# A change to a kernel

A Trainium2 kernel in raw Bass. Each change is traced through the code before it is run; then its result is given, and at the end why.

## The inputs

From the reference program:

~~~python
D_MODEL = 1024
BATCH = 1
SEQ = 256
DEPTH = 1
D_MIX = D_MODEL
HEAD_DIM = 64
D_ATTN = D_MIX // 2
D_CONV = D_MIX - D_ATTN
N_HEADS = D_ATTN // HEAD_DIM
N_KV = 2
HPG = N_HEADS // N_KV
KV_DIM = N_KV * HEAD_DIM
N_MIX_GROUPS = D_MIX // HEAD_DIM
CONV_WIDTH = 3
CMP_LEN = 32
CMP_STRIDE = 16
CMP_HIDDEN = 256
SLC_LEN = 64
N_SELECT = 16
WINDOW = 512
Q_BLOCK = 128
N_BUCKETS = 32
MAX_DISTANCE = 128
N_GROUPS = 8
EXPERTS_PER_GROUP = 8
N_EXPERTS = N_GROUPS * EXPERTS_PER_GROUP
TOP_K = 2
D_EXPERT = D_MODEL // 2
MOE_BLOCK = 128
FORCED_SCORE = 1e4
EPS = 1e-6
N_IN = D_ATTN + 6 * KV_DIM + 3 * N_HEADS + 3 * D_CONV
DEPTH_2 = 2
GRID_W = 64
CTX_LEN = 256
FOURIER_HEADS = 4
FOURIER_HEAD_DIM = D_MODEL // 8
FOURIER_WIDTH = FOURIER_HEADS * FOURIER_HEAD_DIM
N_Q_HEADS = (D_MODEL // 2) // HEAD_DIM
N_KV_HEADS = 2
GQA_GROUP = N_Q_HEADS // N_KV_HEADS
ATTN_WIDTH = N_Q_HEADS * HEAD_DIM
KV_WIDTH = N_KV_HEADS * HEAD_DIM
Q_END = FOURIER_WIDTH + ATTN_WIDTH
WINDOW_2 = 128
def setup_inputs(seed=0):
    out = dict(first_inputs(seed))
    for name, value in second_inputs(seed + 1).items():
        if name != "x":
            out[name + "_2"] = value
    return out
def setup_inputs(seed=0):
    import zlib
    import numpy as np
    out = dict(_drawn_inputs(seed))
    spreads = {}
    factors = {'b_ada': 3.81,
     'norm1_w': 5.698,
     'q_norm_w': 8.0,
     'k_norm_w': 8.0,
     'cmp_pos_k': 8.0,
     'cmp_pos_v': 3.447,
     'out_norm_w': 7.807,
     'norm2_w': 8.0,
     'b_group': 8.0,
     'b_expert': 8.0,
     'ctx_2': 3.863,
     'norm_mix_g_2': 10.471,
     'norm_ffn_g_2': 9.528,
     'attn_sink_2': 8.0,
     'ada_b_2': 2.675,
     'pool_scale_2': 5.573}
    for name, (base, spread) in spreads.items():
        noise = np.random.default_rng([zlib.crc32(name.encode()), seed]).standard_normal(out[name].shape)
        drawn = base * np.exp(spread * noise) if base else spread * noise
        out[name] = jnp.asarray(drawn.astype(out[name].dtype))
    for name, factor in factors.items():
        out[name] = (out[name] * factor).astype(out[name].dtype)
    return out
~~~

## The kernel

This version passes the check below. Parts that the changes do not touch are left out, as marked.

~~~python
import math
from contextlib import ExitStack
import numpy as np
import concourse.bass as bass
from concourse import mybir
F32 = mybir.dt.float32
F32R = mybir.dt.float32r
I32 = mybir.dt.int32
ACT = mybir.ActivationFunctionType
ALU = mybir.AluOpType
AX = mybir.AxisListType
P = 128
T = 256
NT = T // P
D = 1024
KD = D // P
HD = 64
NH = 8
NKV = 2
PAIRS = NH // NKV
EPS = 1e-6
NEG = -1.0e30
SCALE = HD ** -0.5
# ... lines 24 to 55 left out
for _n, _w in [("ident", 128), ("tri", 128), ("ones", 128), ("bd", 128), ("sel", 512), ("iota", SLOTS), ("rev", 8),
# ... lines 57 to 78 left out
MIX_CUTS = (0, 512, 1024, 1280)
class Chain:
    def __init__(self, eng, sem):
        self.eng, self.sem, self.n, self.i = eng, sem, 0, None
    def __call__(self, ins):
        ins.then_inc(self.sem, 1)
        self.n += 1
        at = self.n if self.i is None else self.i * self.per + (self.before + self.n)
        self.eng.wait_ge(self.sem, at)
    def enter(self, i, per):
        self.before, self.n, self.i, self.per = self.n, 0, i, per
# ... lines 90 to 92 left out
def build(nc, A, out):
    with ExitStack() as ctx:
# ... lines 95 to 106 left out
        sem = lambda n: ctx.enter_context(nc.semaphore(n))
        modcol = sb("modcol", [P, 3, 32])
        cw2 = sb("cw2", [P, 2, 2, HD])
# ... lines 110 to 118 left out
        x = sb("x", [P, NT, D])
        xn = sb("xn", [P, NT, D])
        hT = sb("hT", [P, KD, T])
        mixT = sb("mixT", [P, KD, T])
        gB = sb("gB", [P, D])
# ... lines 124 to 128 left out
        ringR, hTR, mixTR, arenaR = (parts(*a) for a in (
            ("ring", [P, NS, CHUNK]), ("hT", [P, KD * T]), ("mixT", [P, KD * T]), ("arena", [P, ARENA])))
        ps = ctx.enter_context(nc.psum_tensor("ps", [P, 8, 512], F32))
# ... lines 132 to 148 left out
        ident, ones, tri = C("ident"), C("ones"), C("tri")
# ... lines 150 to 198 left out
        XeT = mixT[:, :, 0:P]
        gsil = take(FE)
        hexp = gsil
        SGT = prod[:, 0:T]
        heT = prod[:, T:T + FE].rearrange("p (f s) -> p f s", f=FE // P)
        Ye = take(D)
        wrA = Ye[:, 256:256 + KD * 72].rearrange("p (k n) -> p k n", k=KD)
        before8 = prod[:, 384:448].rearrange("p (i j) -> p i j", i=8)
        above, equal = (prod[:, n:n + 128].rearrange("p (t i j) -> p t i j", t=NT, i=8) for n in (128, 256))
        assert at[0] <= 5120
        side = (arena[:, 5120:5120 + CHUNK], modrow[:, 512:512 + CHUNK])
        rk = hTf
        at[0] = 5120
        conb = take(NCONB)
        at[0] = 5120 + CHUNK
        ctx_in = take(NT * D).rearrange("p (t d) -> p t d", t=NT)
        at[0] = 0
        u2 = take(1024).rearrange("p (t n) -> p t n", t=NT)
        T1 = take(2048).rearrange("p (h c n) -> p h c n", h=4, c=2)
        q2 = take(1024).rearrange("p (t n) -> p t n", t=NT)
# ... lines 219 to 225 stand in the diff
        PT2 = xnf.rearrange("p (a n) -> p a n", a=4)
        ctxT = ctx_in.rearrange("p t d -> p (t d)").rearrange("p (k t) -> p k t", k=KD)
        sinkB = small[:, 186:194]
        nM2, s1, s2, se = (small[:, 196 + 4 * n:200 + 4 * n] for n in range(4))
        M3 = small[:, 136:184].rearrange("p (i t h m) -> p i t h m", i=PAIRS, t=NT, h=2)
        cexc, cssc = small[:, 216:218], small[:, 218:220]
        AcolC, BcolC = small[:, 220:228], small[:, 228:236]
        warm = small[:, 236:237]
        rs1 = small[:, 240:244]
        gs = arena[:, 0:1024].rearrange("p (b n) -> p b n", b=4)
        hid = arena[:, 1024:2048].rearrange("p (b n) -> p b n", b=4)
        gL = arenaR[:, 1024:2048].rearrange("p (b n) -> p b n", b=4)
        gH = arenaR[:, 2048:3072].rearrange("p (b n) -> p b n", b=4)
        hH, hL = mixTR, hTR
        rowB = arena[:, 3072:3072 + D]
        poolw = arena[:, 4096:4096 + 2048].rearrange("p (k n) -> p k n", k=KD)
        slot = lambda n, r=ring: r[:, (RMO + n) % NS, :]
        w13, w13L = ((slot(2, r), slot(0, r)) for r in (ring, ringR))
        w13H = (slot(-2, ringR), slot(-1, ringR))
        w2, w2L = ((slot(3, r)[:, 0:2 * D], slot(1, r)[:, 0:2 * D]) for r in (ring, ringR))
        w2H = (slot(3, ringR)[:, 2 * D:4 * D], slot(1, ringR)[:, 2 * D:4 * D])
        def CB(n):
            return conb[:, CONB[n][0]:CONB[n][1]]
        loaded = [sem(f"ring_loaded{s}") for s in range(NS)]
        ring_used = sem("ring_used")
        con_in, x_in, bias_in, bias2_in, tab_in, misc_in, btab_out, out_done = map(
            sem, ["con_in", "x_in", "bias_in", "bias2_in", "tab_in", "misc_in", "btab_out", "out_done"])
        zeroed, cond_ready = sem("zeroed"), sem("cond_ready")
        chainD, chainD2, chainA = sem("chain_dve"), sem("chain_dve2"), sem("chain_act")
        ada_ev, col_tr, col_ev = map(sem, ["ada_ev", "col_tr", "col_ev"])
        nrm_sq, nrm_xn, nrm_tr, nrm_hT = map(sem, ["nrm_sq", "nrm_xn", "nrm_tr", "nrm_hT"])
        x_new, mod_ready = sem("x_new"), sem("mod_ready")
        y_first = sem("y_first")
        win_act, win_dve, q_first = map(sem, ["win_act", "win_dve", "q_first"])
        cv_sq, cv_sum, cv_sd, cv_y, cv_mix = map(sem, ["cv_sq", "cv_sum", "cv_sd", "cv_y", "cv_mix"])
        blk_ready, hid_act, hidT_tr, hidT_ev, kc_mm, kc_n, kc_tr, kc_ready = map(
            sem, ["blk_ready", "hid_act", "hidT_tr", "hidT_ev", "kc_mm", "kc_n", "kc_tr",
                  "kc_ready"])
        tabr_mm, tabr_ev = sem("tabr_mm"), sem("tabr_ev")
        head_ss, head_sd, k_n, k_tr, k_ready = map(sem, ["head_ss", "head_sd", "k_n", "k_tr", "k_ready"])
        q_normed = sem("q_normed")
        a_qn, a_qtr, a_qT, a_s, a_w, a_M, a_E, a_T, a_Ps, a_Pw, a_O, a_done = map(
            sem, ["a_qn", "a_qtr", "a_qT", "a_s", "a_w", "a_M", "a_E", "a_T", "a_Ps", "a_Pw", "a_O", "a_done"])
        at_n, at_tr, at_mix = map(sem, ["at_n", "at_tr", "at_mix"])
        g_mm, g_ev = sem("g_mm"), sem("g_ev")
        lg_mm, lg_gx, lg_ex, lg_mask, lg_rank, xT_tr, xT_ev, ov_ready = map(
            sem, ["lg_mm", "lg_gx", "lg_ex", "lg_mask", "lg_rank", "xT_tr", "xT_ev", "ov_ready"])
        block2_in, context_in, row_in = sem("block2_in"), sem("context_in"), sem("row_in")
        cx_mod, cx_sd, cx_tr, cx_T = map(sem, ["cx_mod", "cx_sd", "cx_tr", "cx_T"])
        side_in = [sem(f"side_in{n}") for n in range(2)]
# ... lines 276 to 283 stand in the diff
        pool_in = sem("pool_in")
        p_tr, p_T, p_y = sem("p_tr"), sem("p_T"), sem("p_y")
        class Signals:
            def __init__(self, name):
                (self.sel, self.tok, self.tokT, self.silu, self.hid, self.tr, self.trT, self.yc, self.out) = (
                    sem(f"{name}_{n}") for n in ("sel", "tok", "tokT", "silu", "hid", "tr", "trT", "yc", "out"))
            def units(self, eng, i, n):
                if i is None:
                    aside = sum(u < n for u in SIDE)
                    if aside:
                        eng.wait_ge(side_used, aside)
                    eng.wait_ge(self.used, NS + RE + n - aside)
                else:
                    eng.wait_ge(self.used, i * UNITS + (self.before + n))
            def th(self, i, per=1, n=1, ahead=0):
                from_0 = ahead + (1 if i is not None and self.used is ring_used else 0)
                return per * from_0 + n if i is None else i * per + (per * from_0 + n)
        first, later = Signals("first"), Signals("later")
        ov_loaded = [sem(f"ov_loaded{s}") for s in range(NS)]
        ov_used = sem("ov_used")
        first.loaded, first.used, first.before = loaded, ring_used, NS + RE + UNITS - 2
        later.loaded, later.used, later.before = ov_loaded, ov_used, NS
# ... lines 306 to 315 left out
        def _(sp):
# ... lines 317 to 323 left out
            front = {n: (A["w_ada"][c], CHUNK) for c, n in enumerate(RA)}
            front.update({n: span(A["w_in"], IN_CUTS[c], IN_CUTS[c + 1]) for c, n in enumerate(RW)})
# ... lines 326 to 332 left out
            for n in range(UNITS):
                src = A[("w1", "w3", "w2")[n // 4]][0:1, n % 4].rearrange("q p n -> p (q n)")
                if n == SIDE[0]:
                    sp.wait_ge(a_done, PAIRS)
                    sp.dma_start(side[0], src).then_inc(side_in[0], 16)
                elif n == SIDE[1]:
# ... lines 339 to 342 left out
                    sp.dma_start(rk, span(A["mix_in"], MIX_CUTS[2], MIX_CUTS[3])[0]).then_inc(context_in, 16)
# ... lines 344 to 370 left out
            load(RM, *span(A["mix_in"], MIX_CUTS[2], MIX_CUTS[3]))
            load(RM + 1, *span(A["mix_in"], MIX_CUTS[1], MIX_CUTS[2]))
            load(RM + 3, A["ada_w_2"][12], CHUNK)
            load(RM + 4, *span(A["mix_in"], MIX_CUTS[0], MIX_CUTS[1]))
# ... lines 375 to 378 left out
            for c in range(2):
                load(RMO + c, A["mix_out"][c], CHUNK)
# ... lines 381 to 404 left out
            for n, (t, a) in enumerate(((0, 0), (0, 512), (1, 0), (1, 512))):
# ... lines 406 to 417 left out
        def _(act):
# ... lines 419 to 428 left out
            def norm(u, ready):
# ... lines 430 to 432 left out
                for t in range(NT):
                    act.wait_ge(*ready(t))
                    link(nc.scalar.activation(xn[:, t, :], x[:, t, :], ACT.Square, accum_out=ss[:, t:t + 1]))
                    nc.scalar.activation(sd2[:, t:t + 1], ss[:, t:t + 1], ACT.Sqrt, scale=1.0 / D, bias=epsc
# ... lines 437 to 476 left out
            nc.scalar.activation(sd24[0:NC, 0:2], SS[0:NC, 0:2], ACT.Sqrt, scale=1.0 / HD,
# ... lines 478 to 485 left out
            nc.scalar.activation(sq, ps[:, 0:2, :].rearrange("p b n -> p (b n)"), ACT.Sqrt, scale=1.0 / HD,
                                 bias=epsc).then_inc(cv_sd, 1)
            act.wait_ge(head_ss, 2)
            nc.scalar.activation(sd24[:, 16:24], SS[:, 16:24], ACT.Sqrt, scale=1.0 / HD, bias=epsc).then_inc(head_sd, 1)
            for t in range(NT):
# ... lines 491 to 496 left out
                nc.scalar.activation(sd24[:, 8 * t:8 * t + 8], SS[:, 8 * t:8 * t + 8], ACT.Sqrt, scale=1.0 / HD,
                                     bias=epsc).then_inc(head_sd, 1)
            for f in range(4):
                last = nc.scalar.activation(mixT[:, 4 + f, :], cT[:, f, :], ACT.Copy, scale=V("outn")[:, 4 + f:5 + f])
            last.then_inc(cv_sd, 1)
            q5 = q.rearrange("p t (h i d) -> p t h i d", h=2, d=HD)
# ... lines 503 to 516 left out
            for u in range(PAIRS):
                if u + 1 < PAIRS:
                    queries(u + 1)
                for b in range(2):
                    act.wait_ge(a_M, 2 * u + b + 1)
                    for h in range(2):
                        for ii, (lo, hi) in enumerate([(0, 256), (256, 384)]):
                            last = nc.scalar.activation(L[:, 2 * b + h, lo:hi], L[:, 2 * b + h, lo:hi], ACT.Exp,
                                                        bias=nM[:, h, 1 + b, ii:ii + 1], accum_out=SM[:, h, 1 + b, ii:ii + 1])
                    if b == 0:
                        for h in range(2):
                            for ii, lo in enumerate([C1, C0]):
# ... lines 529 to 533 left out
            act.wait_ge(a_done, PAIRS)
            act.dma_start(ctx_in, A["ctx"].rearrange("(t p) d -> p t d", p=P)).then_inc(context_in, 16)
            act.wait_ge(head_ss, 5)
            nc.scalar.activation(sd24[:, 0:16], SS[:, 0:16], ACT.Sqrt, scale=1.0 / HD, bias=epsc).then_inc(head_sd, 1)
# ... lines 538 to 546 left out
            nc.scalar.activation(cexc, cssc, ACT.Sqrt, scale=1.0 / D, bias=epsc).then_inc(cx_sd, 1)
            nc.scalar.activation(warm, epsc, ACT.Sqrt)
            for t in range(NT):
                act.wait_ge(x_new, t + 1)
                link(nc.scalar.activation(xn[:, t, :], x[:, t, :], ACT.Square, accum_out=ss[:, t:t + 1]))
                nc.scalar.activation(sd2[:, t:t + 1], ss[:, t:t + 1], ACT.Sqrt, scale=1.0 / D, bias=epsc
# ... lines 553 to 577 left out
            nc.scalar.activation(kvc.rearrange("p t n -> p (t n)"), ps[:, 1, :], ACT.Copy).then_inc(cx_T, 1)
# ... lines 579 to 592 left out
            for t in range(NT):
                act.wait_ge(first.out, NT * (E // QD - 1) + t + 1)
                link(nc.scalar.activation(xn[:, t, :], y[:, t, :], ACT.Square, accum_out=ss[:, t:t + 1]))
                nc.scalar.activation(sd2[:, t:t + 1], ss[:, t:t + 1], ACT.Sqrt, scale=1.0 / D, bias=epsc
# ... lines 597 to 602 left out
            nc.scalar.activation(kv2.rearrange("p t n -> p (t n)"), ps[:, 0, :], ACT.Copy).then_inc(m_ev, 1)
            done(act, RM + 1)
            nc.scalar.activation(q2.rearrange("p t n -> p (t n)"), flat(6, 8), ACT.Copy).then_inc(m_ev, 1)
            q52 = q2.rearrange("p t (h i d) -> p t h i d", h=2, d=HD)
            def queries2(u):
                if u:
                    act.wait_ge(b_qtr, u)
                nc.scalar.activation(qn2, q52[:, :, :, u:u + 1, :].rearrange("p t h i d -> p t h (i d)"), ACT.Copy,
                                     scale=SCALE).then_inc(b_qn, 1)
            def exponentials2(n):
                u, t = n // 2, n % 2
                act.wait_ge(b_M, n + 1)
                for h in range(2):
                    a = 2 * t + h
                    nc.scalar.activation(L2[:, a, 0:256], L2[:, a, 0:256], ACT.Exp, bias=nM2[:, a:a + 1],
                                         accum_out=s1[:, a:a + 1])
# ... lines 619 to 621 left out
                last.then_inc(b_E, 1)
            def copied2(n):
                act.wait_ge(b_T, n + 1)
                nc.scalar.activation(PT2[:, 2 * (n % 2), :], ps[:, 2 * (n % 2), :], ACT.Copy).then_inc(b_Pa, 1)
# ... lines 626 to 628 left out
            def mixed(h):
                act.wait_ge(f_y, h + 1)
                nc.scalar.activation(mixT[:, h, :], ps[:, 6, 0:T], ACT.Copy).then_inc(f_yev, 1)
# ... lines 632 to 698 left out
        def _(dve):
# ... lines 700 to 725 left out
            def norm(u):
                for t in range(NT):
                    dve.wait_ge(nrm_sq, NT * u + t + 1)
                    link(nc.vector.reciprocal(rstd[:, t:t + 1], sd2[:, t:t + 1]))
# ... lines 730 to 767 left out
            for v in range(2):
                pos = V("posk" if v == 0 else "posv")
                for g in range(2):
                    for half in range(2):
                        src = kvT2[:, v, g, 16 * half:16 * half + 240].rearrange("p (n m) -> p m n", m=16)[:, 0:16:2, :]
                        last = tt(blk[:, v, 8 * half:8 * half + 8, g, :], src,
                                  pos[:, 8 * half:8 * half + 8].unsqueeze(2).to_broadcast([P, 8, NC]), ALU.add)
            last.then_inc(blk_ready, 1)
            def head_squares(n, kk):
# ... lines 777 to 779 left out
                link(nc.vector.tensor_reduce(SS[:, 16 + 4 * n:20 + 4 * n], s4.rearrange("p (h d) -> p h d", d=HD), AX.X,
# ... lines 781 to 786 left out
            link(tt(tab[:, :, 0:256], tab[:, :, 0:256], C("cmask").unsqueeze(1).to_broadcast([P, NH, 256]), ALU.add))
# ... lines 788 to 803 left out
            link(nc.vector.reciprocal(sd24[0:NC, 2:4], sd24[0:NC, 0:2]))
            tt(kcn[0:NC, :].rearrange("p (g d) -> p g d", g=2), kcn[0:NC, :].rearrange("p (g d) -> p g d", g=2),
               sd24[0:NC, 2:4].unsqueeze(2).to_broadcast([NC, 2, HD]), ALU.mult).then_inc(kc_n, 1)
# ... lines 807 to 829 left out
            link(nc.vector.reciprocal(RS[:, 16:24], sd24[:, 16:24]))
            for n, kk in enumerate((ksv, kwg)):
                for t in range(NT):
                    k3 = kk[:, t, 0:P].rearrange("p (g d) -> p g d", g=2)
                    r = RS[:, 16 + 4 * n + 2 * t:18 + 4 * n + 2 * t].unsqueeze(2).to_broadcast([P, 2, HD])
                    last = tt(k3, k3, r, ALU.mult)
            last.then_inc(k_n, 1)
            qs = xnf[:, 1024:1536].rearrange("p (h d) -> p h d", d=HD)
            for t in range(NT):
                qt = q[:, t, :].rearrange("p (h d) -> p h d", d=HD)
                h8 = slice(8 * t, 8 * t + 8)
# ... lines 841 to 844 left out
                link(nc.vector.reciprocal(RS[:, h8], sd24[:, h8]))
                last = tt(qt, qt, RS[:, h8].unsqueeze(2).to_broadcast([P, 8, HD]), ALU.mult)
# ... lines 847 to 852 left out
            def conv_norm(a, b):
                return nc.vector.reciprocal(sq[:, a * T:b * T], sq[:, a * T:b * T])
# ... lines 855 to 878 left out
            def probabilities(u):
# ... lines 880 to 884 left out
                link(nc.vector.reciprocal(CO, CO))
                dve.wait_ge(win_act, 7)
                link(tt(COf, COf, G4[:, :, u, :], ALU.mult))
            def combined(u):
                dve.wait_ge(a_O, u + 1)
                link(tt(Ot.rearrange("p h b j d -> p h (b j) d"), ps[:, 6:8, 0:384].rearrange("p h (c d) -> p h c d", d=HD),
                        COf.unsqueeze(3).to_broadcast([P, 2, 6, HD]), ALU.mult))
# ... lines 892 to 906 left out
            tt(mixT[:, 4:8, :], mixT[:, 4:8, :], sq.rearrange("p (f t) -> p f t", f=4), ALU.mult).then_inc(cv_mix, 1)
# ... lines 908 to 920 left out
            dve.wait_ge(a_done, PAIRS)
            at3 = attn.rearrange("p j h d -> p (j h) d")
            sqa = zone[:, 0:1024].rearrange("p (h d) -> p h d", d=HD)
# ... lines 924 to 926 left out
            link(nc.vector.reciprocal(RS[:, 0:16], sd24[:, 0:16]))
            tt(at3, at3, RS[:, 0:16].unsqueeze(2).to_broadcast([P, 16, HD]), ALU.mult).then_inc(at_n, 1)
            dve.wait_ge(at_tr, 1)
            for j in range(4):
                last = ts(mixT[:, j, :], ps[:, 2 + j // 2, (j % 2) * T:(j % 2 + 1) * T], V("outn")[:, j:j + 1], None, ALU.mult)
# ... lines 932 to 937 left out
            tt(wrA, wr[:, :, :], Acol.unsqueeze(2).to_broadcast([P, KD, 72]), ALU.mult).then_inc(at_mix, 1)
            link(tt(before8, C("iota")[:, 0:8].unsqueeze(2).to_broadcast([P, 8, 8]),
                    C("iota")[:, 0:8].unsqueeze(1).to_broadcast([P, 8, 8]), ALU.is_gt))
# ... lines 941 to 943 left out
            link(nc.vector.reciprocal(cexc, cexc))
# ... lines 945 to 949 left out
            for c in range(2):
                half = slice(c * 512, (c + 1) * 512)
# ... lines 952 to 963 left out
            for b, ready in enumerate(((xT_tr, 3), (nrm_tr, 2))):
# ... lines 965 to 968 left out
            b2 = lambda ap: ap.unsqueeze(2).to_broadcast([P, NT, 8])
# ... lines 970 to 972 left out
            rev = C("rev").unsqueeze(1).to_broadcast([P, NT, 8])
# ... lines 974 to 983 left out
            link(tt(pv, lg[:, :, 8:72].rearrange("p t (g e) -> p t e g", g=8),
                    onehot_g.unsqueeze(2).to_broadcast([P, NT, 8, 8]), ALU.mult))
            link(nc.vector.tensor_reduce(ein, pv, AX.X, ALU.add))
            own = ein.unsqueeze(3).to_broadcast([P, NT, 8, 8])
            other = ein.unsqueeze(2).to_broadcast([P, NT, 8, 8])
            tt(above, other, own, ALU.is_gt)
            link(tt(equal, other, own, ALU.is_equal))
            link(tt(equal, equal, before8.unsqueeze(1).to_broadcast([P, NT, 8, 8]), ALU.mult))
# ... lines 992 to 995 left out
            tt(mt, onehot_g.unsqueeze(3).to_broadcast([P, NT, 8, 8]), o2.unsqueeze(2).to_broadcast([P, NT, 8, 8]),
# ... lines 997 to 1008 left out
            per_slot = lambda ap, cols: ap[:, :, cols].unsqueeze(3).to_broadcast([P, NT, QD, SLOTS])
            def select(S, cols):
                iota = C("iota")[:, 0:SLOTS].unsqueeze(1).to_broadcast([P, QD, SLOTS])
# ... lines 1012 to 1027 left out
            def expert_quad(S, i, cols, more):
# ... lines 1029 to 1033 left out
                dve.wait_ge(S.tr, S.th(i))
# ... lines 1035 to 1042 left out
            select(first, slice(0, QD))
# ... lines 1044 to 1046 left out
            link(nc.vector.reciprocal(gp, gsum))
            dve.wait_ge(lg_ex, 2)
            link(ts(w1c, rr, 1.0, None, ALU.add))
            link(nc.vector.reciprocal(w1c, w1c))
# ... lines 1051 to 1057 left out
            link(tt(gat[:, :, 0:E].rearrange("p t (g e) -> p t g e", g=8),
                    onehot_g.unsqueeze(3).to_broadcast([P, NT, 8, 8]), o1.unsqueeze(2).to_broadcast([P, NT, 8, 8]),
                    ALU.mult))
            weigh(first, slice(0, QD), 1)
            dve.wait_ge(g_ev, 2)
            expert_quad(first, None, slice(QD, 2 * QD), True)
# ... lines 1064 to 1076 left out
            rb = lambda ap: ap.unsqueeze(1).to_broadcast([P, NOV, E])
# ... lines 1078 to 1089 left out
            for n, index in enumerate(("eq", "eu")):
# ... lines 1091 to 1096 left out
            expert_quad(first, E // QD - 2, slice(E, E + QD), False)
# ... lines 1098 to 1114 left out
            def residual_ffn(l):
# ... lines 1116 to 1118 left out
                for t, cols, ready in ((0, slice(0, D), (f_out, out0)), (1, slice(0, 512), (y_first, 3 + l)),
                                       (1, slice(512, D), (f_out, out1))):
# ... lines 1121 to 1123 left out
                    if cols.stop == D:
                        last.then_inc(x_new, 1)
            def residual(b0, n, order, ready):
                dve.wait_ge(g_ev, n)
                for t, c in order:
                    ready(t, c)
                    cols = slice(c * 512, (c + 1) * 512)
# ... lines 1131 to 1135 left out
            for t in range(NT):
                dve.wait_ge(nrm_sq, 2 * NT + t + 1)
                link(nc.vector.reciprocal(rstd[:, t:t + 1], sd2[:, t:t + 1]))
# ... lines 1139 to 1144 left out
            def rope(v, heads, sig):
# ... lines 1146 to 1148 left out
                m = [xnf[:, n * 512:n * 512 + w].rearrange("p (t h f) -> p t h f", t=NT, h=heads) for n in range(4)]
                cs = [CB(n).rearrange("p (t f) -> p t f", t=NT).unsqueeze(2).to_broadcast([P, NT, heads, 32])
                      for n in ("rcos", "rsin")]
                for n, (a, b) in enumerate(((x1, 0), (x2, 1), (x1, 1), (x2, 0))):
                    for t in range(NT):
                        last = tt(m[n][:, t], a[:, t], cs[b][:, t], ALU.mult)
                link(last)
                for t in range(NT):
                    tt(x1[:, t], m[0][:, t], m[1][:, t], ALU.subtract)
                    last = tt(x2[:, t], m[2][:, t], m[3][:, t], ALU.add)
                last.then_inc(sig, 1)
            dve.wait_ge(m_ev, 1)
            dve.wait_ge(block2_in, 32)
            rope(kv2[:, :, 0:P], NKV, rope_k)
            split_w(RM + 4, 512)
            dve.wait_ge(m_ev, 2)
            dve.wait_ge(rope_k, 1)
            rope(q2, NH, rope_q)
# ... lines 1167 to 1173 stand in the diff
            def logits2(n):
                u, t = n // 2, n % 2
                a = slice(2 * t, 2 * t + 2)
                dve.wait_ge(b_s, n + 1)
                link(tt(L2[:, a, 0:256], ps[:, a, 0:256],
                        CB("wmask").rearrange("p (t n) -> p t n", t=NT)[:, t:t + 1, :].to_broadcast([P, 2, 256]), ALU.add))
                nc.vector.tensor_reduce(M3[:, u, t, :, 1], ps[:, a, 256:512], AX.X, ALU.max)
                link(nc.vector.tensor_reduce(M3[:, u, t, :, 0], L2[:, a, 0:256], AX.X, ALU.max))
                nc.vector.tensor_reduce(nM2[:, a], M3[:, u, t, :, :], AX.X, ALU.max, negate=True).then_inc(b_M, 1)
            def probabilities2(n):
                a = slice(2 * (n % 2), 2 * (n % 2) + 2)
                dve.wait_ge(b_T, n + 1)
                nc.vector.tensor_copy(PT2[:, 2 * (n % 2) + 1, :], ps[:, 2 * (n % 2) + 1, :]).then_inc(b_Pd, 1)
# ... lines 1187 to 1198 stand in the diff
                    dve.wait_ge(bias2_in, 48)
                m = modrow[:, 3072 + r * 512:3072 + (r + 1) * 512]
                tt(m, ps[:, 5, :], m, ALU.add).then_inc(ada_ev, 1)
            turned2(0)
            logits2(0)
            logits2(1)
            turned2(1)
            for n in range(8):
                probabilities2(n)
                if n < 6:
                    logits2(n + 2)
                if n in (1, 4, 7):
                    ada_third(n // 3)
                if n in (1, 3):
# ... lines 1213 to 1221 stand in the diff
                q = lambda v, n: v[:, n * 1024:(n + 1) * 1024]
                if 0 in quarters:
                    dve.wait_ge(w13_in[s], at if i is None else i * 16 + at)
                    for n in range(4):
                        last = high(q(w13H[s], n), q(w13[s], n))
                    link(last)
                for n in quarters:
                    last = low(q(w13L[s], n), q(w13[s], n), q(w13H[s], n))
                if 3 in quarters:
                    last.then_inc(w13_split, 1)
            def split2_high(g, i):
                s, at = g % 2, 16 * (g // 2 + 1)
                dve.wait_ge(w2_in[s], at if i is None else i * 16 + at)
                link(high(w2H[s], w2[s]))
            def split2_low(g):
                low(w2L[g % 2], w2[g % 2], w2H[g % 2]).then_inc(w2_split, 1)
            done(dve, RMO - 2)
            split13(0, None, range(4))
# ... lines 1240 to 1296 left out
            for t in range(NT):
                dve.wait_ge(nrm_sq, NT * 6 + t + 1)
                link(nc.vector.reciprocal(rstd[:, t:t + 1], sd2[:, t:t + 1]))
                for cols in (slice(0, 512), slice(512, D)):
# ... lines 1301 to 1303 left out
        def _(pe):
            mm, tr = nc.tensor.matmul, nc.tensor.transpose
# ... lines 1306 to 1317 left out
            def columns(l, a, b, bank):
                for n, c in enumerate(ADA_COLS[a:b]):
                    last = tr(ps[:, bank + n // 4, (n % 4) * P:(n % 4 + 1) * P],
                              modrow[:, l * 1536 + c * P:l * 1536 + (c + 1) * P], ident)
# ... lines 1322 to 1329 left out
            def busy(bank, n):
                for _ in range(n):
                    mm(ps[:, bank, 0:256], ident, C("sel")[:, 0:256], start=True, stop=True)
            def norm_tr(u, b0):
                for t in range(NT):
                    pe.wait_ge(nrm_xn, NT * u + t + 1)
                    for k in range(KD):
                        last = tr(ps[:, b0 + k // 2, (k % 2) * T + t * P:(k % 2) * T + (t + 1) * P],
                                  xn[:, t, k * P:(k + 1) * P], ident)
# ... lines 1339 to 1341 left out
            for h in range(NH):
                mm(ps[:, h, 0:384], relb[:, h:h + 1].to_broadcast([NB, P]), oh[:, :], start=True, stop=True
# ... lines 1344 to 1356 left out
            def product(o, h, w, h_first, split, w_low_first=False):
                for n, (a, b) in enumerate(((0, 0), (0, 1), (1, 0)) if w_low_first else ((0, 0), (1, 0), (0, 1))):
# ... lines 1359 to 1367 left out
            def tokens(n, w, cols, banks, split, first=None, parts=None):
# ... lines 1369 to 1371 left out
                c = slice(cols, cols + banks[0].shape[1])
                for t in range(NT):
                    q = slice(t * P, (t + 1) * P)
# ... lines 1375 to 1379 left out
            def features(n, w, tiles, b0, split, w_low_first=False):
                arrived(n + 1)
                wH, wL = parts_of(n, w)
                for f in range(tiles):
                    c = slice(f * P, (f + 1) * P)
# ... lines 1385 to 1416 left out
            for v in range(2):
                for p0 in ((0,) if v == 0 else (0, 32)):
                    for g in range(2):
                        for j in range(2):
                            last = mm(ps[p0:p0 + NC, 7, v * P + g * HD:v * P + (g + 1) * HD],
# ... lines 1422 to 1427 left out
            tr(ps[:, 7, 256:256 + NC], kcn[0:NC, :], ident[0:NC, 0:NC]).then_inc(kc_tr, 1)
# ... lines 1429 to 1443 left out
            for n, kk in enumerate((ksv, kwg)):
                for t in range(NT):
                    last = tr(ps[:, 2, n * T + t * P:n * T + (t + 1) * P], kk[:, t, 0:P], ident)
# ... lines 1447 to 1450 left out
            def queries(u):
                pe.wait_ge(a_qn, u + 1)
                for t in range(NT):
                    last = tr(ps[:, 1, 256 + t * P:256 + (t + 1) * P], qn[:, t, :, :].rearrange("p h d -> p (h d)"), ident)
                last.then_inc(a_qtr, 1)
            def scores(u):
                pe.wait_ge(a_qT, u + 1)
                for b, (kT, b0) in enumerate(((kTs, 2), (kTw, 4))):
# ... lines 1459 to 1462 left out
                    for h in range(2):
                        r = slice(64 * h, 64 * h + 64)
# ... lines 1465 to 1470 left out
            def transposes(u, b):
                pe.wait_ge(a_E, 2 * u + b + 1)
                for h in range(2):
                    for c in range(3):
                        last = tr(ps[:, 2 + 2 * b + h, c * P:(c + 1) * P], L[:, 2 * b + h, c * P:(c + 1) * P], ident)
                    if b == 0:
                        last = tr(ps[0:47, 2 + h, 384:512], L[:, h, C1:C1 + 47], ident)
                last.then_inc(a_T, 1)
            def values(u):
# ... lines 1480 to 1483 left out
                for h in range(2):
                    o = lambda b, ii: ps[:, 6 + h, (2 * b + ii) * HD:(2 * b + ii + 1) * HD]
                    for ii in range(2):
                        mm(o(0, ii), PTs[0:47, h, 384:512], vc[0:47, ii, h, :], start=True, stop=True)
                    for b, (PT, kv) in enumerate(((PTs, ksv), (PTw, kwg))):
                        vv = [kv[:, t, P + h * HD:P + (h + 1) * HD] for t in range(NT)]
                        mm(o(1 + b, 0), PT[:, h, 0:P], vv[0], start=True, stop=False)
                        mm(o(1 + b, 0), PT[:, h, P:2 * P], vv[1], start=False, stop=True)
                        last = mm(o(1 + b, 1), PT[:, h, 2 * P:3 * P], vv[0], start=True, stop=True)
# ... lines 1493 to 1500 left out
            for u, (a, b, c) in enumerate((((2,), (), (3,)), ((4,), (5,), (6,)), ((7,), (8,), (9,)), ((10,), (11,), ()))):
# ... lines 1502 to 1512 left out
                if u + 1 < PAIRS:
# ... lines 1514 to 1516 left out
            values(PAIRS - 1)
# ... lines 1518 to 1520 left out
            def project_out(n0, src, b0, ks, first, tiles=(0, 1), parts=(0, 1), mark=False):
                for c in parts:
                    arrived(n0 + c)
                    w = ring_view(n0 + c, KD)
                    for t in tiles:
                        for n, k in enumerate(ks):
# ... lines 1527 to 1533 left out
            project_out(RO, mixT, 4, range(4, KD), True, (0,))
            pe.wait_ge(a_done, PAIRS)
# ... lines 1536 to 1538 left out
            for j in range(4):
                for t in range(NT):
                    last = tr(ps[:, 2 + j // 2, (j % 2) * T + t * P:(j % 2) * T + (t + 1) * P],
                              a2[:, 1 - t, j * P:(j + 1) * P], ident)
            last.then_inc(at_tr, 1)
            project_out(RO, mixT, 4, range(4, KD), True, (1,))
            pe.wait_ge(at_mix, 1)
            project_out(RO, mixT, 4, range(4), False, parts=(0,))
            pe.wait_ge(mod_ready, 2)
            pe.wait_ge(misc_in, 64)
            for k in range(KD):
                mm(ps[:, 0, 144:216], Bcol[:, k:k + 1].to_broadcast([P, P]), wr[:, k, :], start=(k == 0), stop=(k == KD - 1))
            project_out(RO, mixT, 4, range(4), False, parts=(1,), mark=True)
            def turned_x(t, b, bank):
                for k in range(4):
                    last = tr(ps[:, bank, k * P:(k + 1) * P], x[:, t, (4 * b + k) * P:(4 * b + k + 1) * P], ident)
# ... lines 1555 to 1593 left out
            def expert_quad(S, i, more):
# ... lines 1595 to 1614 left out
                rows = [slice(u * SLOTS, (u + 1) * SLOTS) for u in range(QD)]
                if S is later:
                    gather(S, i, 0)
                for j in range(2):
# ... lines 1619 to 1627 left out
                    if j == 0:
                        pe.wait_ge(S.sel, S.th(i, 2, 2))
                        for t in range(NT):
                            tr(ps[:, 2, t * P:(t + 1) * P], SG[:, t, :], ident)
                if S is first and not more:
                    for t in range(NT):
                        for m in range(2):
                            mm(ps[:, 4 + 2 * t + m, :], ident, x[:, t, m * 512:(m + 1) * 512], start=False, stop=True,
                               skip_group_check=True)
                pe.wait_ge(S.hid, S.th(i))
                for f in range(FE // P):
                    last = tr(ps[:, 3, f * P:(f + 1) * P], hexp[:, f * P:(f + 1) * P], ident)
                last.then_inc(S.tr, 1)
# ... lines 1641 to 1660 left out
            for k in range(KD):
                for t in range(NT):
                    last = tr(ps[:, k // 2, (k % 2) * T + t * P:(k % 2) * T + (t + 1) * P],
                              ctx_in[:, t, k * P:(k + 1) * P], ident)
# ... lines 1665 to 1691 left out
            tokens(RM, 256, 0, [ps[:, 0, t * 256:(t + 1) * 256] for t in range(NT)], low_parts(2, 7), parts=kvw
                   ).then_inc(ring_used, 1)
            pe.wait_ge(x_new, 2 * NT)
            tokens(RM + 1, 512, 0, [ps[:, 6 + t, :] for t in range(NT)], low_parts(2, 8)).then_inc(ring_used, 3)
            pe.wait_ge(rope_k, 1)
            for n, kk in enumerate((kv2, kvc)):
                for t in range(NT):
                    last = tr(ps[:, 1, n * T + t * P:n * T + (t + 1) * P], kk[:, t, 0:P], ident)
            last.then_inc(kt2_tr, 1)
            tokens(RM + 4, 512, 0, [ps[:, 2 + t, :] for t in range(NT)], low_parts(2, 9)).then_inc(ring_used, 2)
            def queries2(u):
                pe.wait_ge(b_qn, u + 1)
                for t in range(NT):
                    last = tr(ps[:, 7, t * P:(t + 1) * P], qn2[:, t, :, :].rearrange("p h d -> p (h d)"), ident)
                last.then_inc(b_qtr, 1)
            def scores2(n):
                u, t = n // 2, n % 2
                pe.wait_ge(b_qT, u + 1)
# ... lines 1710 to 1719 stand in the diff
                for h in range(2):
                    a = 2 * (n % 2) + h
                    for k in range(4):
                        last = tr(ps[:, a, k * P:(k + 1) * P], L2[:, a, k * P:(k + 1) * P], ident)
                last.then_inc(b_T, 1)
# ... lines 1725 to 1738 stand in the diff
                    pe.wait_ge(f_T1ev, h)
                for c, n in enumerate(("cosn", "sinn")):
                    F = CB(n).rearrange("p (t n) -> p t n", t=NT)
                    for t in range(NT):
                        last = mm(ps[:, 6, c * T:(c + 1) * T], u2[:, t, h * P:(h + 1) * P], F[:, t, :], start=(t == 0),
                                  stop=(t == NT - 1))
                last.then_inc(f_T1, 1)
            def mixed(h):
                pe.wait_ge(f_T1ev, 4)
                if h:
                    pe.wait_ge(f_yev, h)
                for c, n in enumerate(("cosd", "nsind")):
                    last = mm(ps[:, 6, 0:T], CB(n), T1[:, h, c, :], start=(c == 0), stop=(c == 1))
                last.then_inc(f_y, 1)
            def ada(n):
                if n in (4, 8):
                    pe.wait_ge(ada_ev, 5 + n // 4)
                ada_chunk(RL1 + n, 5, n % 4, 1)
# ... lines 1757 to 1762 left out
            scores2(1)
            queries2(1)
            spectrum(0)
            spectrum(1)
            gap = {0: (lambda: ada(2), lambda: spectrum(2)), 1: (lambda: ada(3), lambda: spectrum(3)),
                   2: (lambda: ada(4), lambda: ada(5)), 3: (lambda: mixed(0), lambda: ada(6)),
                   4: (lambda: ada(7), lambda: mixed(1)), 5: (lambda: ada(8), lambda: (ada(9), mixed(2))),
                   6: (lambda: ada(10), lambda: mixed(3)), 7: (lambda: ada(11), lambda: None)}
            for n in range(8):
                transposes2(n)
                gap[n][0]()
                if n < 6:
                    scores2(n + 2)
                values2(n)
                if n in (1, 3):
                    queries2(n // 2 + 2)
                gap[n][1]()
            pe.wait_ge(ada_ev, 8)
            pe.wait_ge(f_yev, 4)
# ... lines 1782 to 1798 stand in the diff
                s = g % 2
                at = lambda per, v: v if i is None else i * per + v
                wH, wL = (r(v[s]).rearrange("p (k n) -> p k n", k=KD) for v in (w13H, w13L))
                pe.wait_ge(w13_split, at(2, g + 1))
                for f in range(2):
                    b = 2 * s + f
                    for j in range(2):
                        col = slice(j * FCH + f * P, j * FCH + (f + 1) * P)
                        o = ps[:, b, j * T:(j + 1) * T]
                        for k in range(KD):
                            mm(o, wH[:, k, col], hh[:, k, :], start=(k == 0), stop=False)
                            mm(o, wL[:, k, col], hh[:, k, :], start=False, stop=False)
                        if i is None and c == 0 and f == 0 and j == 0:
                            pe.wait_ge(h_split, 2 * l + 6)
                        for k in range(KD):
                            last = mm(o, wH[:, k, col], hl[:, k, :], start=False, stop=(k == KD - 1))
                    last.then_inc(f_h, 1)
                vH, vL = (r(v[s]).rearrange("p (k n) -> p k n", k=2) for v in (w2H, w2L))
                pe.wait_ge(w2_split, at(2, g + 1))
                def down(f, t, m):
                    b = 2 * s + f
                    o = ps[:, 4 + 2 * t + m, :]
                    tk, col = slice(t * P, (t + 1) * P), slice(m * 512, (m + 1) * 512)
# ... lines 1822 to 1859 left out
            for t, (a, b) in enumerate(((0, P + reach), (P - reach, T))):
# ... lines 1861 to 1892 left out
def constants():
# ... lines 1894 to 1896 left out
    def put(into, where, n, v):
        a, b = where[n]
        into[:, a:b] = np.asarray(v, f).reshape(P, b - a)
    put(con, CON, "ident", np.eye(P))
# ... lines 1901 to 1914 left out
    tiled = lambda m: m.reshape(NT, P, -1).transpose(1, 0, 2)
# ... lines 1916 to 1921 left out
    for g, w in enumerate((2, 4, 8, 16)):
# ... lines 1923 to 1926 left out
    put(conb, CONB, "pool", tiled(pool.reshape(T, 4 * T)))
    row, col = (n // 64).astype(f), (n % 64).astype(f)
    inv = (f(10000.0) ** (-np.arange(16, dtype=f) / f(16))).astype(f)
    ang = np.concatenate([row[:, None] * inv, col[:, None] * inv], 1).astype(f)
# ... lines 1931 to 1936 left out
def kernel(**inputs):
    import concourse.bacc as _bacc
    from concourse.bass_utils import run_bass_kernel_spmd as _run
    a = {k: np.asarray(v) for k, v in inputs.items()}
    col = lambda v: np.reshape(v, (-1, P)).T
    con, conb, oh = constants()
    kn = a["k_norm_w"][0]
    vec = np.concatenate([
        col(a["norm1_w"]), col(a["norm2_w"]), col(a["out_norm_w"]), col(a["norm_mix_g_2"]), col(a["norm_ffn_g_2"]),
        col(a["pool_scale_2"]), col(a["c"]), col(a["c_2"]), col(a["c_ctx_2"]),
        col(np.concatenate([a["q_norm_w"][0]] * 2)), col(np.concatenate([kn, kn], 1)), col(a["cmp_pos_k"]),
        col(a["cmp_pos_v"]), col(a["conv_w"])], 1)
    def by_row(w, cuts=None):
        cuts = cuts or (0, w.shape[-1])
        parts = [w[..., a:b].reshape(*w.shape[:-2], -1, P, b - a).swapaxes(-3, -2).reshape(*w.shape[:-2], P, -1)
                 for a, b in zip(cuts[:-1], cuts[1:])]
        return np.concatenate(parts, -1)
    def by_column(w, n):
# ... lines 1955 to 1960 stand in the diff
        "adab": biases.reshape(3, 12, 4, P).transpose(0, 2, 1, 3).reshape(3, 4, 1536),
        "w_ada": by_column(a["w_ada"][0], 512), "ada_w_2": by_column(a["ada_w_2"], 512).reshape(24, P, CHUNK),
        "w_in": by_row(a["w_in"][0], IN_CUTS), "cmp_k_w1": by_row(a["cmp_k_w1"][0]), "cmp_v_w1": by_row(a["cmp_v_w1"][0]),
        "cmp_k_w2": by_row(a["cmp_k_w2"][0]), "cmp_v_w2": by_row(a["cmp_v_w2"][0]), "w_out": by_column(a["w_out"][0], 512),
# ... lines 1965 to 1971 stand in the diff
        "f2": by_row(a["ffn_w2_2"].reshape(2, NF, FCH, D)),
        "final_g": a["final_g_2"], "pscale": a["pool_scale_2"][0],
    }
    arrays = {k: np.ascontiguousarray(v) for k, v in arrays.items()}
    nc = _bacc.Bacc("TRN2", target_bir_lowering=False, num_devices=1)
    A = {k: nc.dram_tensor(f"in_{k}", v.shape, F32, kind="ExternalInput").ap() for k, v in arrays.items()}
    out = nc.dram_tensor("out", (1, T, D), F32, kind="ExternalOutput").ap()
    build(nc, A, out)
    r = _run(nc, [{f"in_{k}": v for k, v in arrays.items()}], core_ids=[0])
    return r.results[0]["out"]
~~~

## The check

Each version is built for the chip and then run in the instruction-level simulator with its race detector on. The run must end, and the outputs must be finite and agree with the reference within bounds. A version can fail by a data race, a semaphore race, a deadlock, NaN or inf, wrong values, a read of memory that it has not written, or a refusal by the build. The simulator fills memory that was never written with NaN and refuses most reads of bytes that still belong to an earlier tile. The race detector takes semaphore waits and drains, with what follows from them, as order. Queue order serves between TensorE's matmuls and transposes, except in the row-tile case below; on another engine it does not order a compute instruction's write after an earlier compute instruction's read, whatever the distance. It also counts as data races, when nothing orders them, two engines on one PSUM bank and 32-partition quadrant, reads included; two matmuls from different row tiles of one tiling mode into one bank and quadrant; and two Pool instructions in which different Q7 cores both read or both write the same 16 partitions, the cores being counted from each operand's start partition. A wait on an engine's compute instruction covers its earlier compute instructions. Most reads of SBUF or PSUM bytes last written under another tensor's name are refused, padding included.

## Change 1, to the kernel above

~~~diff
--- before.py
+++ after.py
@@ -219,7 +219,6 @@
         kv2 = take(512).rearrange("p (t n) -> p t n", t=NT)
         kvc = wr.rearrange("p k n -> p (k n)")[:, 0:512].rearrange("p (t n) -> p t n", t=NT)
         assert at[0] <= 5200
-        attn2 = q2.rearrange("p t (h d) -> p t h d", d=HD)
         kT2, kcT2, qT2 = gB[:, 0:256], gB[:, 256:512], gB[:, 512:768]
         qn2 = gB[:, 768:1024].rearrange("p (t h d) -> p t h d", t=2, h=2)
         L2 = ctx_in.rearrange("p t d -> p (t d)").rearrange("p (a n) -> p a n", a=4)
@@ -276,8 +275,8 @@
         side_used = sem("side_used")
         m_ev, rope_q, rope_k, kt2_tr, kt2_ev, f_T1, f_T1ev, f_y, f_yev = map(
             sem, ["m_ev", "rope_q", "rope_k", "kt2_tr", "kt2_ev", "f_T1", "f_T1ev", "f_y", "f_yev"])
-        b_qn, b_qtr, b_qT, b_s, b_M, b_E, b_T, b_Pa, b_Pd, b_O, b_done, at2_tr, at2_mix = map(
-            sem, ["b_qn", "b_qtr", "b_qT", "b_s", "b_M", "b_E", "b_T", "b_Pa", "b_Pd", "b_O", "b_done", "at2_tr", "at2_mix"])
+        b_qn, b_qtr, b_qT, b_s, b_M, b_E, b_T, b_Pa, b_Pd, b_R, b_O, b_done = map(
+            sem, ["b_qn", "b_qtr", "b_qT", "b_s", "b_M", "b_E", "b_T", "b_Pa", "b_Pd", "b_R", "b_O", "b_done"])
         f_h, f_s, f_g, f_out, h_split, w_low, w13_split, w2_split = map(
             sem, ["f_h", "f_s", "f_g", "f_out", "h_split", "w_low", "w13_split", "w2_split"])
         w13_in, w2_in = ([sem(f"{n}_in{s}") for s in range(2)] for n in ("w13", "w2"))
@@ -1167,7 +1166,6 @@
             dve.wait_ge(kt2_tr, 1)
             nc.vector.tensor_copy(gB[:, 0:512], ps[:, 1, :]).then_inc(kt2_ev, 1)
             dve.wait_ge(rope_q, 1)
-            at5 = attn2.rearrange("p t (h i) d -> p t h i d", h=2)
             def turned2(u):
                 dve.wait_ge(b_qtr, u + 1)
                 nc.vector.tensor_copy(qT2, ps[:, 7, 0:T]).then_inc(b_qT, 1)
@@ -1187,12 +1185,13 @@
                 dve.wait_ge(b_E, n + 1)
                 link(tt(s1[:, a], s1[:, a], s2[:, a], ALU.add))
                 link(tt(s1[:, a], s1[:, a], se[:, a], ALU.add))
-                link(nc.vector.reciprocal(rs1[:, a], s1[:, a]))
+                nc.vector.reciprocal(rs1[:, a], s1[:, a]).then_inc(b_R, 1)
             def combined2(n):
                 u, t = n // 2, n % 2
                 dve.wait_ge(b_O, n + 1)
-                tt(at5[:, t, :, u, :], ps[:, 4, t * P:(t + 1) * P].rearrange("p (h d) -> p h d", h=2),
-                   rs1[:, 2 * t:2 * t + 2].unsqueeze(2).to_broadcast([P, 2, HD]), ALU.mult).then_inc(b_done, 1)
+                link(nc.vector.tensor_copy(kv2[:, t, 0:P], ps[:, 4, T + t * P:T + (t + 1) * P]))
+                tt(mixT[:, 4 + u, t * P:(t + 1) * P], ps[:, 4, t * P:(t + 1) * P], kv2[:, t, 0:P], ALU.mult
+                   ).then_inc(b_done, 1)
             def ada_third(r):
                 done(dve, RL1 + 4 * r + 3)
                 if r == 0:
@@ -1213,9 +1212,6 @@
                     turned2(n // 2 + 2)
                 combined2(n)
             columns(2, 0, 8, 2, 4)
-            dve.wait_ge(at2_tr, 1)
-            nc.vector.tensor_copy(mixT[:, 4:8, :].rearrange("p k t -> p (k t)"),
-                                  ps[:, 0:2, :].rearrange("p b n -> p (b n)")).then_inc(at2_mix, 1)
             modulation(modcol[:, 1, 16:32], V("nffn0"))
             def split13(g, i, quarters):
                 s, at = g % 2, 16 * (g // 2 + 1)
@@ -1710,10 +1706,11 @@
                 if n > 1:
                     pe.wait_ge(b_Pa, n - 1)
                     pe.wait_ge(b_Pd, n - 1)
-                for h in range(2):
-                    r = slice(64 * h, 64 * h + 64)
-                    mm(ps[:, 2 * t + h, 0:256], qT2[r, t * P:(t + 1) * P], kT2[r, :], start=True, stop=True)
-                    last = mm(ps[:, 2 * t + h, 256:512], qT2[r, t * P:(t + 1) * P], kcT2[r, :], start=True, stop=True)
+                for c, keys in enumerate((kT2, kcT2)):
+                    for h in range(2):
+                        r = slice(64 * h, 64 * h + 64)
+                        last = mm(ps[:, 2 * t + h, c * T:(c + 1) * T], qT2[r, t * P:(t + 1) * P], keys[r, :], start=True,
+                                  stop=True)
                 last.then_inc(b_s, 1)
             def transposes2(n):
                 pe.wait_ge(b_E, n + 1)
@@ -1725,14 +1722,18 @@
             def values2(n):
                 pe.wait_ge(b_Pa, n + 1)
                 pe.wait_ge(b_Pd, n + 1)
+                t = n % 2
                 if n:
                     pe.wait_ge(b_done, n)
+                for k in range(4):
+                    for h in range(2):
+                        vv = (kv2, kvc)[k // 2][:, k % 2, P + h * HD:P + (h + 1) * HD]
+                        mm(ps[h * HD:(h + 1) * HD, 4, t * P:(t + 1) * P], vv, PT2[:, 2 * t + h, k * P:(k + 1) * P],
+                           start=(k == 0), stop=(k == 3))
+                pe.wait_ge(b_R, n + 1)
                 for h in range(2):
-                    a = 2 * (n % 2) + h
-                    for k in range(4):
-                        vv = (kv2, kvc)[k // 2][:, k % 2, P + h * HD:P + (h + 1) * HD]
-                        last = mm(ps[:, 4, a * HD:(a + 1) * HD], PT2[:, a, k * P:(k + 1) * P], vv, start=(k == 0),
-                                  stop=(k == 3))
+                    last = mm(ps[h * HD:(h + 1) * HD, 4, T + t * P:T + (t + 1) * P],
+                              rs1[:, 2 * t + h:2 * t + h + 1].to_broadcast([P, HD]), ident, start=True, stop=True)
                 last.then_inc(b_O, 1)
             def spectrum(h):
                 if h:
@@ -1782,17 +1783,10 @@
             project_out(RMO, mixT, 4, range(4), True, (1,))
             columns(2, 0, 8, 2)
             pe.wait_ge(b_done, 8)
-            af = attn2.rearrange("p t h d -> p t (h d)")
-            for j in range(4):
-                for t in range(NT):
-                    last = tr(ps[:, j // 2, (j % 2) * T + t * P:(j % 2) * T + (t + 1) * P],
-                              af[:, t, j * P:(j + 1) * P], ident)
-            last.then_inc(at2_tr, 1)
             project_out(RMO, mixT, 4, range(4), True, (0,))
             pe.wait_ge(col_ev, 4)
             pe.wait_ge(g_ev, 1)
             gate_row(1, 4, 2)
-            pe.wait_ge(at2_mix, 1)
             project_out(RMO, mixT, 4, range(4, KD), False, mark=True)
             def ffn_step(l, c, i=None):
                 g = NF * l + c
@@ -1955,6 +1949,8 @@
         return by_row(np.moveaxis(w.reshape(*w.shape[:-1], -1, n), -2, -3))
     def by_quad(w):
         return by_row(w).reshape(E // QD, QD, P, 4, CHUNK // 4).transpose(0, 3, 2, 1, 4).reshape(E // QD, 4, P, CHUNK)
+    paired = a["mix_out_w_2"][0, 512:].reshape(2, PAIRS, HD, D).swapaxes(0, 1).reshape(512, D)
+    mix_out = np.concatenate([a["mix_out_w_2"][0, :512], paired])
     biases = np.stack([a["b_ada"][0], a["ada_b_2"][0], a["ada_b_2"][1]])
     arrays = {
         "con": con, "conb": conb, "oh": oh, "vec": vec, "x": a["x"][0], "ctx": a["ctx_2"][0],
@@ -1965,7 +1961,7 @@
         "rel_bias": a["rel_bias"], "wr": by_row(np.concatenate([a["w_group"][0], a["w_expert"][0]], 1)),
         "br": np.concatenate([a["b_group"][0], a["b_expert"][0]]),
         "w1": by_quad(a["w1"][0]), "w3": by_quad(a["w3"][0]), "w2": by_quad(a["w2"][0]),
-        "mix_in": by_row(a["mix_in_w_2"][0], MIX_CUTS), "mix_out": by_column(a["mix_out_w_2"][0], 512),
+        "mix_in": by_row(a["mix_in_w_2"][0], MIX_CUTS), "mix_out": by_column(mix_out, 512),
         "sink": a["attn_sink_2"][0], "pool_w": by_row(a["pool_w_2"][0].reshape(D, 256)),
         "f13": by_row(np.concatenate([np.moveaxis(a[n].reshape(2, D, NF, FCH), 2, 1)
                                       for n in ("ffn_w1_2", "ffn_w3_2")], -1)),
~~~

### Trace

1. The hunks in order:
   - `attn2` over `q2` is dropped.
   - Semaphores `at2_tr` and `at2_mix` go; `b_R` arrives.
   - `at5` goes.
   - `probabilities2` signals `b_R` on the reciprocal into `rs1`.
   - `combined2` copies bank 4, columns 256 up, into `kv2[:, t, 0:P]`, then multiplies into `mixT[:, 4+u]`.
   - The DVE copy from banks 0 and 1 into `mixT` goes.
   - `scores2` swaps its loops (banks 2t, 2t+1).
   - `values2` writes the transposed product into bank 4 and adds two broadcast matmuls.
   - The eight PE transposes and the wait for `at2_mix` go.
   - The host permutes rows 512 and up of `mix_out`.

2. `scores2` order. At n=0 the writes are h0 into bank 0 columns 0:256, h1 into bank 1 columns 0:256, then h0 and h1 into columns 256:512. Row tile 0 (partitions 0-63) touches only bank 2t, and row tile 64 only bank 2t+1. Could two row tiles meet in one bank? No: `2 * t + h` binds the bank to h. Each matmul is start and stop at once, so clearing bits spoils nothing. `last` is still the last issued, and the Trainium skill's TensorE page states that matmuls complete in program order, so `b_s` covers all four.

3. `values2` arithmetic. lhsT is `vv` [128 keys, 64], rhs is `PT2[:, 2t+h, kP:(k+1)P]` [128 keys, 128 queries], out is [64, 128] at partitions 64h. `transposes2` puts keys on partitions, so the contraction is over keys. k=0,1 use `kv2` and k=2,3 use `kvc`, matching the column order in `L2`. All dtypes are F32, and the output starts at 0 or 64, legal column tiles.

4. Accumulation bits. The groups for h=0 and h=1 are open together in bank 4. Does the second start clear the first? The Trainium skill's PSUM page limits a zero region to the bank times the quadrants written: h=0 is quadrants 0-1, h=1 is quadrants 2-3. They are separate. The broadcast matmuls start in the same bank at columns 256+128t, after both groups have stopped; only bits are cleared, so the data in columns 128t stays. The row tile is the full 128 for both.

5. Broadcast. out[m, q] = sum over p of `rs1[p, 2t+h]` times ident[p, q], which is rs1[q] for every m. That is the softmax denominator inverse of query q in head half h. `rs1` columns 2t, 2t+1 are both written by `reciprocal(rs1[:, a], ...)` with a = 2(n%2)..+2. Stride-0 lhsT already has legal uses such as `Bcol[...].to_broadcast`.

6. `b_R` counting. n=0: one increment, the wait is 1. n=3: wait 4. n=7: wait 8, increments 8. Only DVE increments it. `probabilities2(n)` needs `b_T` n+1 and `b_E` n+1, both produced before `values2(n)` on PE. Before it on DVE stands `combined2(n-1)`, needing `b_O` n, from `values2(n-1)`. At n=1 DVE runs probabilities, logits2(3), ada_third(0), turned2(2), combined2(1); turned2(2) needs `queries2(2)`, which PE issues after values2(1), which needs only `b_R` 2, already given. No cycle. At n=7, ada(11) stands before values2(7), so ada_third(2) is met.

7. Lost `link` on the reciprocal. Who reuses its operands? `s1` is rewritten by ACT in exponentials2(n+2), which waits `b_M` n+3, incremented by a later DVE instruction; a wait on it covers the reciprocal. `rs1` columns are rewritten by probabilities2(n+2), after combined2(n) waited `b_O` n+1, whose increment sits on the last matmul reading `rs1`. Closed both ways. The printed chain increments change by -8 and +8, and the chain waits follow its own counter.

8. `kv2[:, t, 0:P]` as scratch. Keys there were read by PE transposes under `kt2_tr`; DVE has `dve.wait_ge(kt2_tr, 1)` earlier. V sits at columns P and up, untouched. Copy then multiply has the `link`. The rewrite two trips later (n=0 to n=2) comes after the link wait of combined2(1), which covers the multiply of n=0. The multiply has one PSUM input and one SBUF input, both from partition 0.

9. Bank 4 between engines. PE writes at n wait `b_done` n, incremented by the last DVE read of trip n-1. The first trip has no such wait, as before; the bank was already written there by the old version. After trip 7 PE waits `b_done` 8 before `project_out(..., (0,))` reaches banks 4 and 5; tile 1 uses 6 and 7. Bank 5 alone serves ada.

10. `mixT[:, 4:8]` is now written during attention. Earlier split parts may live there under `mixTR`; `tokens(RM + 4, ...)` reads on PE precede `values2(0)`, and combined2(0) waits `b_O` 1. ACT's `mixed(h)` writes chunks 0..3 only. The last reads come after `b_done` 8, with eight writes covering u=0..3 and t=0,1, all 128 partitions, under the name `mixT`.

11. Removed waits. `at2_mix` guarded the DVE reads of banks 0 and 1, and those transposes are gone too. `at2_tr` also held DVE before `modulation`; `split13` still has `done(dve, RMO - 2)`, and `col_ev` 4 still stands on PE. Loads in the left-out SP lines, such as those into `poolw` over `kv2`, are not printed, so their gates cannot be checked.

12. Host order. Head for (h, u) is 4h+u, from `"p t (h i d)"` with i=u. Original row is 512+(4h+u)64+d. `reshape(2, PAIRS, HD, D).swapaxes(0, 1)` gives row 128u+64h+d, which is chunk 4+u, partition 64h+d. It agrees with step 3. Rows 0:512 are unchanged, and the shape stays 1024 by 1024.

13. Weighing. No fault was followed to a failure. The riskiest new access is the pair of interleaved groups in bank 4, closed by `ps[h * HD:(h + 1) * HD, 4, ...]` keeping them in separate quadrants; next is the shared use of bank 4, closed by `pe.wait_ge(b_done, n)`. What remains is a group check or an unseen load gate. The forecast is a pass.

Verdict before the run: it passes the check (chance of passing: 84 in 100).

### Result

The version passed the check. It also gave the right result on a Trainium2 chip.

## Why change 1 passed

A near version failed with a data race:

~~~text
PsumBankConflict: PSUM bank conflict (core 0): PE WRITE(ps) and the earlier DVE READ(ps) both use PSUM bank 4, partitions 0-31, and nothing orders them: the earlier instruction is DVE instruction #694 and engine PE is only synchronized with DVE instructions through #692.
Prior Instruction I-2215 : DVE TensorTensor wait:S[chain_dve2]>=45 out=[dt.float32@mixT_set+1920:[[2048, 128], [1, 128]]] in=[dt.float32@ps_set+2176:[[4096, 128], [1, 128]], dt.float32@arena_set+4352:[[11264, 128], [1, 128]]] op=AluOpType.mult  update:S[b_done]++1
[cut]
~~~

From that version to this one:

~~~diff
--- before.py
+++ after.py
@@ -1783,9 +1783,9 @@
             project_out(RMO, mixT, 4, range(4), True, (1,))
             columns(2, 0, 8, 2)
+            pe.wait_ge(b_done, 8)
             project_out(RMO, mixT, 4, range(4), True, (0,))
             pe.wait_ge(col_ev, 4)
             pe.wait_ge(g_ev, 1)
             gate_row(1, 4, 2)
-            pe.wait_ge(b_done, 8)
             project_out(RMO, mixT, 4, range(4, KD), False, mark=True)
             def ffn_step(l, c, i=None):
~~~

The easiest place to break was the handover of PSUM bank 4. `combined2` reads `ps[:, 4, t * P:(t + 1) * P]` on the DVE, and soon afterwards `project_out(RMO, mixT, 4, range(4), True, (0,))` makes the PE write that bank. The old transposes of `af` needed `pe.wait_ge(b_done, 8)`. With them gone, the wait looks needed only for the new `mixT` chunks, but it also protects bank 4.

The near version placed it after `gate_row(1, 4, 2)`. Its message names a DVE multiply with output offset 1920 in `mixT`, which is 7 x 256 + 128, and input offset 2176 in `ps`, which is 4 x 512 + 128. That is trip n=7, with u=3 and t=1. The write is likely the first one of `project_out` for tile 0. The printed version waits before it.

Inside the loop, `pe.wait_ge(b_done, n)` does the same for `values2`. The two open groups of bank 4 lie at partitions 0-63 and 64-127, and the Trainium skill's PSUM page says that a start clears bits only in the quadrants written. In `scores2`, each row tile keeps its own bank. The deciding rule comes from the check and the PSUM page: two engines on one bank and quadrant must be ordered, reads included.

The trace in hindsight. Step 9 decided it: it placed `b_done` 8 before the tile 0 projection into bank 4, the very order that the near version lacked. Step 4 closed the open groups by quadrant. Step 6 is false in "which needs only `b_R` 2": `values2(1)` also waits for `b_Pa` 2, `b_Pd` 2 and `b_done` 1. All three come from work ahead of `turned2(2)`, so its conclusion stands. Step 10 guessed that split parts may lie in `mixT`, and step 11 left the load gates open because their lines are not printed; the pass shows that neither is a fault in this version, and it settles the group check doubted in step 13.

To carry over. When a removed block leaves a semaphore wait behind, list every buffer and PSUM bank that the wait guarded before moving it. Here `b_done` covered bank 4 as well as the data in `mixT`.
